# A change to a kernel

A Trainium2 kernel in Tile for eight cores. Each change is traced through the code before it is run; then its result is given, and at the end why.

## The inputs

From the reference program:

~~~python
D_MODEL = 1024
BATCH = 1
SEQ = 1024
DEPTH = 1
PLE_DIM = 256
NORM_EPS = 1e-6
S5_WIDTH = 512
S5_GROUP = 16
S5_GROUPS = S5_WIDTH // S5_GROUP
S5_STATE = 64
S5_DT_MIN = 1e-3
S5_DT_MAX = 1e-1
LRU_WIDTH = 1280
LRU_HEADS = 10
LRU_HEAD_DIM = LRU_WIDTH // LRU_HEADS
LRU_C = 8.0
CONV_WIDTH = 4
IN_SPLITS = (
    S5_WIDTH,
    2 * S5_WIDTH,
    2 * S5_WIDTH + LRU_WIDTH,
    2 * S5_WIDTH + 2 * LRU_WIDTH,
    2 * S5_WIDTH + 2 * LRU_WIDTH + D_MODEL,
)
IN_COLS = 2 * S5_WIDTH + 2 * LRU_WIDTH + 2 * D_MODEL
kernel_name = 'hybrid_s5_rglru_gated_parallel'
~~~

The reference program's inputs, by name, type and shape, before any split over the cores:

~~~text
x: bfloat16 [1, 1024, 1024]
p: bfloat16 [1, 1, 1024, 256]
g_pre: bfloat16 [1, 1024]
w_in: bfloat16 [1, 1024, 5632]
s5_a_re: bfloat16 [1, 32, 64]
s5_a_im: bfloat16 [1, 32, 64]
s5_log_dt: bfloat16 [1, 32]
s5_b_re: bfloat16 [1, 32, 64, 16]
s5_b_im: bfloat16 [1, 32, 64, 16]
s5_c_re: bfloat16 [1, 32, 16, 64]
s5_c_im: bfloat16 [1, 32, 16, 64]
s5_d: bfloat16 [1, 512]
w_glu: bfloat16 [1, 512, 1024]
w_bs: bfloat16 [1, 512, 1024]
conv_w: bfloat16 [1, 4, 1280]
conv_b: bfloat16 [1, 1280]
lru_w_a: bfloat16 [1, 10, 128, 128]
lru_b_a: bfloat16 [1, 1280]
lru_w_x: bfloat16 [1, 10, 128, 128]
lru_b_x: bfloat16 [1, 1280]
lru_lambda: bfloat16 [1, 1280]
w_bl: bfloat16 [1, 1280, 1024]
w_out: bfloat16 [1, 1024, 1024]
g_post: bfloat16 [1, 1024]
w_ple: bfloat16 [1, 256, 1024]
w_ple_gate: bfloat16 [1, 1024, 1024]
~~~

## The kernel

This version passes the check below.

~~~python
import math
from concourse import bass, mybir
from concourse.libnrt import PhysicalAddress, get_dma_mask_from_physical, logical_to_physical_core_id
from concourse.masks import make_identity
AF = mybir.ActivationFunctionType
OP = mybir.AluOpType
BF = mybir.dt.bfloat16
F32 = mybir.dt.float32
I32 = mybir.dt.int32
EPS = 1e-6
ALL = [list(range(8))]
def input_shard_spec():
    A = ("core_a", "core_b", "hbm")
    return {
        "x": (None, A, None),
        "p": (None, None, A, None),
        "s5_a_re": (None, A, None),
        "s5_a_im": (None, A, None),
        "s5_log_dt": (None, A),
        "s5_b_re": (None, A, None, None),
        "s5_b_im": (None, A, None, None),
        "s5_c_re": (None, A, None, None),
        "s5_c_im": (None, A, None, None),
        "s5_d": (None, A),
    }
def kernel(tc, ins, outs):
    nc = tc.nc
    V, S, G, PE, SP = nc.vector, nc.scalar, nc.gpsimd, nc.tensor, nc.sync
    with (
        tc.sbuf_pool(name="sb", bufs=1) as sb,
        tc.psum_pool(name="ps", bufs=1) as pp,
        tc.manual_schedule(),
    ):
        def T(shape, dt, name, **kw):
            return sb.tile(shape, dt, name=name, **kw)
        def mm(name):
            return pp.tile([128, 512], F32, name=name, tag="mm", bufs=4)
        def tp(shape, dt, name):
            return pp.tile(shape, dt, name=name, tag="tp", bufs=1)
        def TS(o, i, s1, s2, o0, o1=None, eng=None):
            if o1 is None:
                (eng or V).tensor_scalar(out=o, in0=i, scalar1=s1, scalar2=None, op0=o0)
            else:
                (eng or V).tensor_scalar(out=o, in0=i, scalar1=s1, scalar2=s2, op0=o0, op1=o1)
        def TT(o, a, b, op, eng=None):
            (eng or V).tensor_tensor(out=o, in0=a, in1=b, op=op)
        def STT(o, a, s, b, o0, o1, **kw):
            V.scalar_tensor_tensor(out=o, in0=a, scalar=s, in1=b, op0=o0, op1=o1, **kw)
        def t4(name, shape=(128, 4), dt=F32):
            return T(list(shape), dt, name)
        def bcast_last(ap, n):
            return ap.unsqueeze(len(ap.shape)).broadcast_to([*ap.shape, n])
        xo = T([128, 1024], BF, "xo")
        SP.dma_start(out=xo[:], in_=ins["x"][0])
        rows = T([32, 128], BF, "rows")
        S.dma_start(out=rows[0:8, :], in_=ins["g_pre"][0].rearrange("(k p) -> k p", p=128))
        one1 = T([128, 1], F32, "one1")
        V.memset(one1[:], 1.0)
        hT = [T([128, 9, 512], BF, f"hT{j}", tag=f"big{j}") for j in range(2)]
        for j in range(2):
            V.memset(hT[j][:, 0, :].rearrange("p (k i) -> p k i", k=4)[:, :, 125:128], 0.0)
        pv = V.partition_id()
        qv = nc.s_assert_within(V.snap(pv & 3), 0, 3)
        gv4 = nc.s_assert_within(V.snap((pv >> 2) * 4), 0, 4)
        pv8 = nc.s_assert_within(pv, 0, 7)
        vheads = (
            nc.s_assert_within(V.snap(pv + (pv >> 2)), 0, 8),
            nc.s_assert_within(V.snap((pv >> 2) * 5 + 4), 0, 9),
        )
        dmy = T([128, 1], F32, "dmy", bufs=2)
        S.activation(dmy[:], one1[:], AF.Sqrt)
        idb = T([128, 128], BF, "idb")
        make_identity(nc, idb[:])
        ioi = T([128, 137], I32, "ioi", tag="ioi")
        G.iota(ioi[:, 0:9], pattern=[[1, 9]], base=0, channel_multiplier=0)
        G.iota(ioi[:, 9:137], pattern=[[8, 128]], base=0, channel_multiplier=0)
        iof = T([128, 137], F32, "iof", tag="iof")
        G.tensor_copy(iof[:], ioi[:])
        pid = SP.partition_id()
        h0 = nc.s_assert_within(SP.snap(pid + (pid >> 2)), 0, 8)
        he_ = nc.s_assert_within(SP.snap((pid >> 2) * 5 + 4), 0, 9)
        heads = (h0, he_)
        wsb = T([128, 8, 896], BF, "wsb", tag="wsb")
        def wload(c0, n, start):
            SP.dma_start(
                out=wsb[:, :, c0:c0 + n],
                in_=ins["w_in"][0, :, bass.ds(start, n)].rearrange("(k p) n -> p k n", p=128),
            )
        wload(0, 64, pid * 64)
        wload(64, 64, pid * 64 + 512)
        wload(128, 128, h0 * 128 + 1024)
        lrow = T([80, 128], BF, "lrow")
        SP.dma_start(out=lrow[0:40, :], in_=ins["conv_w"][0].rearrange("t (h d) -> (t h) d", d=128))
        for i, nm in enumerate(("conv_b", "lru_b_a", "lru_b_x", "lru_lambda")):
            SP.dma_start(out=lrow[40 + 10 * i:50 + 10 * i, :], in_=ins[nm][0].rearrange("(h d) -> h d", d=128))
        srow = T([9, 64], BF, "srow")
        cnl = T([64, 2, 64], BF, "cnl")
        bst = T([128, 2, 4, 16], BF, "bst")
        ldt = T([128, 4], BF, "ldt")
        G.dma_start(out=ldt[:], in_=ins["s5_log_dt"][0:1, :].broadcast_to([128, 4]))
        G.dma_start(out=srow[0:4, :], in_=ins["s5_a_re"][0])
        G.dma_start(out=srow[4:8, :], in_=ins["s5_a_im"][0])
        G.dma_start(out=srow[8:9, :], in_=ins["s5_d"][0:1, :])
        hcc = tc.collective(replica_groups=ALL, shared_outs=[t[:] for t in hT], sems=2)
        cc = hcc.__enter__()
        G.dma_start(out=cnl[:, 0, :], in_=ins["s5_c_re"][0].rearrange("g c n -> (g c) n"))
        G.dma_start(out=cnl[:, 1, :], in_=ins["s5_c_im"][0].rearrange("g c n -> (g c) n"))
        sgn = T([128, 1], F32, "sgn")
        V.memset(sgn[0:64], 1.0)
        V.memset(sgn[64:128], -1.0)
        TWO_PI = 6.283185
        hpi = T([128, 1], F32, "hpi")
        V.memset(hpi[:], TWO_PI / 4)
        u2 = T([128, 1026], BF, "u2", tag="u2")
        V.memset(u2[64:128, 0:1], 0.0)
        lxp = T([128, 1028], BF, "lxp", tag="lxp")
        V.memset(lxp[:, 0:3], 0.0)
        Sx = T([128, 4, 132], BF, "Sx")
        V.memset(Sx[:, :, 0:1], 0.0)
        AE = T([128, 4, 128], F32, "AE")
        V.memset(AE[:, :, 0:1], 0.0)
        cy = T([128, 4], F32, "cy")
        V.memset(cy[:], 0.0)
        Xp = T([128, 8, 320], BF, "Xp", tag="Xp")
        gpt = tp([128, 8], BF, "gpt")
        PE.transpose(gpt[:], rows[0:8, :], idb[0:8, 0:8])
        gpre = T([128, 8], F32, "gpre")
        junk = T([128, 1024], BF, "junk", tag="mj")
        ss = T([128, 2], F32, "ss")
        S.activation(junk[:, 0:512], xo[:, 0:512], AF.Square, scale=1.0 / 32, accum_out=ss[:, 0:1])
        STT(junk[:, 512:1024], xo[:, 512:1024], 1.0 / 1024, xo[:, 512:1024], OP.mult, OP.mult, accum_out=ss[:, 1:2])
        ve = T([128, 1], F32, "ve")
        STT(ve[:], ss[:, 0:1], EPS, ss[:, 1:2], OP.add, OP.add)
        sq = T([128, 1], F32, "sq")
        S.activation(sq[:], ve[:], AF.Sqrt)
        rstd = T([128, 1], F32, "rstd")
        V.reciprocal(rstd[:], sq[:])
        V.tensor_copy(gpre[:], gpt[:])
        hn = T([128, 1024], BF, "hn", tag="hn")
        hown = [T([128, 4, 128], BF, f"hown{j}", tag=f"hown{j}") for j in range(2)]
        hpss = []
        for j in range(2):
            cs = slice(j * 512, j * 512 + 512)
            TS(hn[:, cs], xo[:, cs], rstd[:], None, OP.mult)
            hps = pp.tile([128, 4, 128], BF, name="hps", tag="y", bufs=2)
            for k in range(4):
                PE.transpose(hps[:, k, :], hn[:, j * 512 + k * 128:j * 512 + k * 128 + 128], idb[:])
            hpss.append(hps)
        for j in range(2):
            TT(hown[j][:], hpss[j][:], bcast_last(gpre[:, 4 * j:4 * j + 4], 128), OP.mult)
        def send(cc, i, dst, src, **pat):
            inc = cc.remote_dma_broadcast_einops(dst, src, remote_sem=cc.sems[i], **pat)
            cc.wait_inc(cc.sems[i], inc, acquire=[dst])
        for j in range(2):
            send(cc, j, hT[j][:, 1:9, :], hown[j][:].rearrange("p k i -> p (k i)"), repeat="R p f -> S p R f")
        hcc.__exit__(None, None, None)
        for hf in range(2):
            G.dma_start(out=bst[hf * 64:hf * 64 + 64, 0], in_=ins["s5_b_re"][0].rearrange("g n c -> n g c"))
            G.dma_start(out=bst[hf * 64:hf * 64 + 64, 1], in_=ins["s5_b_im"][0].rearrange("g n c -> n g c"))
        V.tensor_copy(wsb[0:1, 0, 256:257], hown[1][0:1, 0, 0:1])
        V.tensor_copy(wsb[0:1, 0, 384:640:128], hown[1][0:1, 0, 0:2])
        V.tensor_copy(wsb[0:1, 0, 640:641], hown[1][0:1, 0, 0:1])
        wload(256, 128, he_ * 128 + 1024)
        wload(640, 256, pid * 256 + 3584)
        wa = T([128, 2, 128], BF, "wa")
        wx = T([128, 2, 128], BF, "wx")
        V.tensor_copy(wa[0:1, :, 0], hown[1][0:1, 0, 0:2])
        V.tensor_copy(wx[0:1, :, 0], hown[1][0:1, 0, 0:2])
        for u in range(2):
            SP.dma_start(out=wa[:, u, :], in_=ins["lru_w_a"][0, bass.ds(heads[u], 1)].rearrange("u i j -> i (u j)"))
            SP.dma_start(out=wx[:, u, :], in_=ins["lru_w_x"][0, bass.ds(heads[u], 1)].rearrange("u i j -> i (u j)"))
        wload(384, 128, h0 * 128 + 2304)
        wload(512, 128, he_ * 128 + 2304)
        Vp = T([128, 9, 320], BF, "Vp")
        G.memset(Vp[:], 0.0)
        Xq = T([128, 4, 576], BF, "Xq")
        dt_ = t4("dt_")
        S.activation(dt_[:], ldt[:], AF.Exp)
        spp = tp([64, 9], BF, "spp")
        PE.transpose(spp[:], srow[:], idb[0:9, 0:9])
        spar = T([128, 9], F32, "spar")
        V.tensor_copy(spar[0:64], spp[:])
        V.tensor_copy(spar[64:128], spp[:])
        warm = mm("warm")
        for _ in range(4):
            PE.matmul(warm[:], lhsT=hn[:, 896:1024], rhs=hn[:, 0:512], start=True, stop=True)
        are, aim, dsk = spar[:, 0:4], spar[:, 4:8], spar[0:64, 8:9]
        zr, zi = t4("zr"), t4("zi")
        TT(zi[:], aim, dt_[:], OP.mult)
        TT(zr[:], are, dt_[:], OP.mult)
        MAGIC = 12582912.0
        fr, kq = t4("fr"), t4("kq")
        TS(fr[:], zi[:], 1.0 / (2 * math.pi), None, OP.mult)
        TS(kq[:], fr[:], MAGIC, None, OP.add)
        STT(fr[:], kq[:], MAGIC, fr[:], OP.subtract, OP.subtract)
        EE = t4("EE", (128, 9, 4))
        TT(EE[:], bcast_last(iof[:, 0:9], 4), zr[:].unsqueeze(1).broadcast_to([128, 9, 4]), OP.mult)
        frs = t4("frs")
        TS(frs[:], fr[:], sgn[:], None, OP.mult)
        th = t4("th")
        S.activation(th[:], zr[:], AF.Tanh, scale=0.5)
        S.activation(EE[:], EE[:], AF.Exp)
        S.activation(AE[:, :, 1:128], bcast_last(EE[:, 8, :], 127), AF.Copy)
        qq = T([128, 548], F32, "qq", tag="z1")
        qp = qq[:, 0:36].rearrange("p (m g) -> p m g", g=4)
        TT(qp, bcast_last(iof[:, 0:9], 4), fr[:].unsqueeze(1).broadcast_to([128, 9, 4]), OP.mult)
        TT(
            qq[:, 36:548].rearrange("p (g b) -> p g b", g=4),
            iof[:, 9:137].unsqueeze(1).broadcast_to([128, 4, 128]), bcast_last(frs[:], 128), OP.mult,
        )
        lps = pp.tile([128, 80], BF, name="lps", tag="S", bufs=1)
        PE.transpose(lps[:], lrow[:], idb[0:80, 0:80])
        lpar = T([128, 8, 2], F32, "lpar")
        for u in range(2):
            V.tensor_copy(lpar[:, :, u:u + 1], lps[:].rearrange("p (i h) -> p i h", h=10)[:, :, bass.ds(vheads[u], 1)])
        lam = lpar[:, 7, :]
        nab = T([128, 2], F32, "nab")
        STT(nab[:], lam, -1.0, lam, OP.mult, OP.min)
        cps = tp([64, 2, 64], BF, "cps")
        for j in range(2):
            PE.transpose(cps[:, j, :], cnl[:, j, :], idb[0:64, 0:64])
        for _ in range(7):
            PE.matmul(warm[:], lhsT=hn[:, 896:1024], rhs=hn[:, 0:512], start=True, stop=True)
        pq = PE.partition_id()
        q2 = nc.s_assert_within(PE.snap((pq & 3) * 2), 0, 6)
        q21 = nc.s_assert_within(PE.snap((pq & 3) * 2 + 1), 1, 7)
        ws = T([128, 548], F32, "ws", tag="z2")
        wc = T([128, 548], F32, "wc", tag="z3")
        TS(ws[:], qq[:], MAGIC, None, OP.add)
        TS(wc[:], qq[:], 0.25, MAGIC, OP.add, OP.add)
        STT(ws[:], ws[:], MAGIC, qq[:], OP.subtract, OP.subtract)
        STT(wc[:], wc[:], MAGIC, qq[:], OP.subtract, OP.subtract)
        cc_ = T([128, 2, 4, 16], F32, "cc_")
        for hf in range(2):
            S.activation(cc_[hf * 64:hf * 64 + 64].rearrange("p a g c -> p a (g c)"), cps[:], AF.Copy)
        bb_ = bst
        hba = T([128, 2, 2], F32, "hba")
        TS(hba[:], lpar[:, 5:7, :], 0.5, None, OP.mult, eng=G)
        rl = T([128, 2], F32, "rl")
        TS(rl[:], lam, -1.0, 0.0, OP.mult, OP.max, eng=G)
        ee = T([128, 2], F32, "ee")
        S.activation(ee[:], nab[:], AF.Exp)
        uu = T([128, 2], F32, "uu")
        TS(uu[:], ee[:], 1.0, None, OP.add, eng=G)
        den = T([128, 2], F32, "den")
        TS(den[:], uu[:], 1.0, 1e-30, OP.subtract, OP.max, eng=G)
        is1 = T([128, 2], F32, "is1")
        TS(is1[:], uu[:], 1.0, None, OP.is_equal, eng=G)
        TT(is1[:], is1[:], ee[:], OP.mult, G)
        dn, dn2 = t4("dn"), t4("dn2")
        TT(dn[:], are, are, OP.mult)
        TT(dn2[:], aim, aim, OP.mult)
        om = t4("om")
        TS(om[:], th[:], -1.0, 1.0, OP.mult, OP.add)
        TT(dn[:], dn[:], dn2[:], OP.add)
        V.reciprocal(om[:], om[:])
        V.reciprocal(dn[:], dn[:])
        em = t4("em")
        STT(em[:], th[:], 2.0, om[:], OP.mult, OP.mult)
        sn_, cs_ = T([128, 548], F32, "sn_"), T([128, 548], F32, "cs_")
        sh = t4("sh")
        S.activation(sh[:], ws[:, 4:8], AF.Sin, scale=TWO_PI / 2)
        S.activation(sn_[:], ws[:], AF.Sin, scale=TWO_PI)
        S.activation(cs_[:], wc[:], AF.Sin, scale=-TWO_PI, bias=hpi[:])
        lu = T([128, 2], F32, "lu")
        S.activation(lu[:], uu[:], AF.Ln)
        zer = T([128, 256], BF, "zer")
        V.memset(zer[:], 0.0)
        swp = T([128, 128], BF, "swp", tag="swp")
        V.tensor_copy(swp[:, 0:64], idb[:, 64:128])
        V.tensor_copy(swp[:, 64:128], idb[:, 0:64])
        V.memset(Xp[:], 0.0)
        V.reciprocal(den[:], den[:])
        G.memset(Xq[:], 0.0)
        TT(lu[:], lu[:], ee[:], OP.mult, G)
        TT(lu[:], lu[:], den[:], OP.mult, G)
        TT(lu[:], lu[:], is1[:], OP.add, G)
        sp4 = T([128, 2], F32, "sp4")
        TT(sp4[:], lu[:], rl[:], OP.add, G)
        TS(sp4[:], sp4[:], 4.0, None, OP.mult, eng=G)
        nsp4 = T([128, 2], F32, "nsp4")
        TS(nsp4[:], sp4[:], -1.0, None, OP.mult, eng=G)
        dmy0 = T([128, 1], F32, "dmy0")
        S.activation(dmy0[:], one1[:], AF.Tanh)
        Ct = cs_[:, 36:548].rearrange("p (g b) -> p g b", g=4)
        Dt = sn_[:, 36:548].rearrange("p (g b) -> p g b", g=4)
        wglu = T([128, 4, 1024], BF, "wglu")
        wbs = T([128, 4, 1024], BF, "wbs")
        wbl = T([128, 10, 1024], BF, "wbl")
        wo = T([128, 8, 1024], BF, "wo")
        po = T([128, 256], BF, "po")
        gpost = T([128, 1024], BF, "gpost")
        for t in (wglu, wbs, wbl, wo):
            G.tensor_copy(t[0:1, 0::2, 0], hT[1][0:1, 1, 0:t.shape[1] // 2])
        G.tensor_copy(gpost[0:1, 0:1], hT[1][0:1, 1, 0:1])
        SP.dma_start(out=po[:], in_=ins["p"][0, 0])
        for t, nm, nk in ((wglu, "w_glu", 4), (wbs, "w_bs", 4), (wbl, "w_bl", 10), (wo, "w_out", 8)):
            for k in range(0, nk, 2):
                SP.dma_start(out=t[:, k:k + 2], in_=ins[nm][0, k * 128:(k + 2) * 128, :].rearrange("(k p) n -> p k n", p=128))
        SP.dma_start(out=gpost[:], in_=ins["g_post"][0:1, :].broadcast_to([128, 1024]))
        a2s = T([128, 1024], BF, "a2s", tag="a2s")
        a2l = T([128, 1024], BF, "a2l", tag="mj")
        a2g = T([128, 8, 2, 128], BF, "a2g")
        a2e = T([128, 256], BF, "a2e", tag="iof")
        ens = T([128, 2], F32, "ens")
        r2s = T([128, 8, 128], BF, "r2s")
        r2l = T([128, 8, 128], BF, "r2l")
        r2g = T([128, 8, 2, 128], BF, "r2g")
        r2e = T([128, 8, 256], BF, "r2e")
        rns = T([128, 8, 2], F32, "rns")
        def proj_part(ps, c0, h, ks):
            for k in ks:
                PE.matmul(
                    ps[:], lhsT=wsb[:, k, c0:c0 + 128],
                    rhs=hT[k // 4][:, 1 + 4 * h:5 + 4 * h, (k % 4) * 128:(k % 4) * 128 + 128],
                    start=(k == 0), stop=(k == 7),
                )
        def proj(c0, h, name):
            ps = mm(name)
            proj_part(ps, c0, h, range(8))
            return ps
        def quarter(ps, c0, off, fresh):
            for k in range(8):
                PE.matmul(
                    ps[:, off:off + 256], lhsT=wsb[:, k, c0:c0 + 128],
                    rhs=hT[k // 4][:, bass.ds(q21, 2), (k % 4) * 128:(k % 4) * 128 + 128],
                    start=(fresh and k == 0), stop=(k == 7), skip_group_check=True,
                )
        first = {}
        for ks in (range(4), range(4, 8)):
            for c0, h in ((0, 0), (0, 1), (128, 0), (128, 1)):
                if (c0, h) not in first:
                    first[c0, h] = mm("pf")
                proj_part(first[c0, h], c0, h, ks)
        cm = t4("cm")
        STT(cm[:], sh[:], -2.0, sh[:], OP.mult, OP.mult)
        PR, PI = t4("PR", (128, 9, 4)), t4("PI", (128, 9, 4))
        TT(PI[:], EE[:], sn_[:, 0:36].rearrange("p (m g) -> p m g", g=4), OP.mult)
        am = t4("am", (128, 2, 4))
        TT(am[:, 0, :], em[:], cm[:], OP.mult)
        TT(PR[:], EE[:], cs_[:, 0:36].rearrange("p (m g) -> p m g", g=4), OP.mult)
        TT(am[:, 0, :], am[:, 0, :], em[:], OP.add)
        V.tensor_copy(am[:, 1, :], PI[:, 1, :])
        TT(am[:, 0, :], am[:, 0, :], cm[:], OP.add)
        c1, c2 = t4("c1", (128, 8, 4)), t4("c2", (128, 8, 4))
        d1, d2 = t4("d1", (128, 9, 4)), t4("d2", (128, 9, 4))
        V.tensor_copy(d1[0:64], PR[0:64])
        TS(d1[64:128], PI[64:128], -1.0, None, OP.mult)
        TS(d2[0:64], PI[0:64], -1.0, None, OP.mult)
        TS(d2[64:128], PR[64:128], -1.0, None, OP.mult)
        f1, f2, f3, f4 = [T([128, 9, 4, 16], F32, f"f{i}", tag="a", bufs=4) for i in range(4)]
        def over_p(t, n):
            return t.unsqueeze(1).broadcast_to([128, n, 4, 16])
        TT(f3[:], bcast_last(d1[:], 16), over_p(cc_[:, 0], 9), OP.mult, G)
        TT(f4[:], bcast_last(d2[:], 16), over_p(cc_[:, 1], 9), OP.mult, G)
        TT(Vp[:].rearrange("q p (g c) -> q p g c", g=4)[:, :, :, 0:16], f3[:], f4[:], OP.add, G)
        zz = t4("zz", (128, 2, 4))
        zt1, zt2 = t4("zt1"), t4("zt2")
        TT(zz[:, 0, :], am[:, 0, :], are, OP.mult)
        TT(zt1[:], am[:, 1, :], aim, OP.mult)
        TT(zz[:, 1, :], am[:, 1, :], are, OP.mult)
        TT(zt2[:], am[:, 0, :], aim, OP.mult)
        TT(zz[:, 0, :], zz[:, 0, :], zt1[:], OP.add)
        TT(zz[:, 1, :], zz[:, 1, :], zt2[:], OP.subtract)
        TT(zz[:], zz[:], dn[:].unsqueeze(1).broadcast_to([128, 2, 4]), OP.mult)
        V.tensor_copy(c1[0:64], PR[0:64, 0:8, :])
        V.tensor_copy(c1[64:128], PI[64:128, 0:8, :])
        TS(c2[0:64], PI[0:64, 0:8, :], -1.0, None, OP.mult)
        V.tensor_copy(c2[64:128], PR[64:128, 0:8, :])
        bR, bI = t4("bR", (128, 4, 16)), t4("bI", (128, 4, 16))
        b1, b2, b3, b4 = [t4(f"b{i}", (128, 4, 16)) for i in range(4)]
        zrb, zib = bcast_last(zz[:, 0, :], 16), bcast_last(zz[:, 1, :], 16)
        TT(b1[:], zrb, bb_[:, 0], OP.mult)
        TT(b2[:], zib, bb_[:, 1], OP.mult)
        TT(b3[:], zrb, bb_[:, 1], OP.mult)
        TT(b4[:], zib, bb_[:, 0], OP.mult)
        TT(bR[:], b1[:], b2[:], OP.subtract)
        TT(bI[:], b3[:], b4[:], OP.add)
        dgw = T([128, 8, 128], BF, "dgw")
        for j in range(8):
            TS(dgw[:, j, :], idb[:], lpar[:, j % 4, j // 4:j // 4 + 1], None, OP.mult)
        xcc = tc.collective(
            replica_groups=ALL, shared_outs=[rns[:], r2g[:], r2e[:], r2s[:], r2l[:]], sems=5
        )
        cc = xcc.__enter__()
        def t0(h):
            ps = first[0, h]
            c0 = h * 512
            S.activation(u2[0:64, c0:c0 + 512], ps[0:64, :], AF.Copy)
            V.tensor_copy(u2[64:128, c0 + 1:c0 + 513], u2[0:64, c0:c0 + 512])
            tg = T([128, 512], BF, "tg", tag="tA", bufs=2)
            S.activation(tg[64:128, :], ps[64:128, :], AF.Tanh, scale=0.5)
            STT(a2s[64:128, c0:c0 + 512], tg[64:128, :], 1.0, ps[64:128, :], OP.add, OP.mult)
        def lx(h):
            S.activation(lxp[:, 3 + h * 512:515 + h * 512], first[128, h][:], AF.Copy)
        m2t = T([128, 1280], BF, "m2")
        cvt = T([128, 1280], BF, "cvt")
        hh = T([128, 1024], BF, "hh", tag="hh")
        hp = T([128, 2, 256], BF, "hp")
        lxe = T([128, 260], BF, "lxe", tag="ioi")
        kept = {}
        SEG = {(0, 0): (0, 512), (0, 1): (512, 512), (1, 0): (1024, 256)}
        def conv(u, h):
            o, n = SEG[u, h]
            src, c0 = (lxp, h * 512) if u == 0 else (lxe, 0)
            pc = mm("pc")
            for k in range(4):
                PE.matmul(pc[:, 0:n], lhsT=dgw[:, u * 4 + k, :], rhs=src[:, c0 + k:c0 + k + n], start=(k == 0), stop=(k == 3))
            if u == 0:
                TS(cvt[:, o:o + n], pc[:, 0:n], lpar[:, 4, u:u + 1], None, OP.add)
            else:
                S.activation(cvt[:, o:o + n], pc[:, 0:n], AF.Identity, bias=lpar[:, 4, u:u + 1])
        def gates(u, h):
            o, n = SEG[u, h]
            c = cvt[:, o:o + n]
            pr = mm("pr")
            PE.matmul(pr[:, 0:n], lhsT=wa[:, u, :], rhs=c, start=True, stop=True)
            pi = mm("pi")
            PE.matmul(pi[:, 0:n], lhsT=wx[:, u, :], rhs=c, start=True, stop=True)
            thr = T([128, 512], F32, "thr", bufs=3)
            S.activation(thr[:, 0:n], pr[:, 0:n], AF.Tanh, scale=0.5, bias=hba[:, 0, u:u + 1])
            thi = T([128, 512], BF, "thi", bufs=2)
            S.activation(thi[:, 0:n], pi[:, 0:n], AF.Tanh, scale=0.5, bias=hba[:, 1, u:u + 1])
            gx = T([128, 512], BF, "gx", tag="gx", bufs=3)
            STT(gx[:, 0:n], thi[:, 0:n], 1.0, c, OP.add, OP.mult)
            kept[u, h] = (thr, gx)
        def gates2(u, h):
            o, n = SEG[u, h]
            thr, gx = kept[u, h]
            a = T([128, 512], F32, "a", tag="a", bufs=4)
            S.activation(a[:, 0:n], thr[:, 0:n], AF.Exp, scale=nsp4[:, u:u + 1], bias=nsp4[:, u:u + 1])
            t = T([128, 512], BF, "t", tag="t", bufs=2)
            S.activation(t[:, 0:n], thr[:, 0:n], AF.Tanh, scale=sp4[:, u:u + 1], bias=sp4[:, u:u + 1])
            aa = T([128, 512], BF, "aa", bufs=2)
            TT(aa[:, 0:n], a[:, 0:n], a[:, 0:n], OP.mult, G)
            kept[u, h] = (a, gx)
            kept["aat", u, h] = (aa, t)
        def gates3(u, h):
            o, n = SEG[u, h]
            aa, t = kept["aat", u, h]
            STT(m2t[:, o:o + n], aa[:, 0:n], 1.0, t[:, 0:n], OP.add, OP.mult)
        def bmul(u, h):
            o, n = SEG[u, h]
            a, gx = kept[u, h]
            b = T([128, 512], BF, "b", bufs=2)
            TT(b[:, 0:n], gx[:, 0:n], m2t[:, o:o + n], OP.mult)
            return a, b
        def scan0(h):
            a, b = bmul(0, h)
            c0 = h * 512
            V.tensor_tensor_scan(
                out=hh[:, c0:c0 + 512], data0=a[:], data1=b[:],
                initial=0.0 if h == 0 else hh[:, c0 - 1:c0], op0=OP.mult, op1=OP.add,
            )
        def scan_e():
            a, b = bmul(1, 0)
            V.tensor_tensor_scan(
                out=hp[:, 0, :], data0=a[:, 0:256], data1=b[:, 0:256], initial=0.0, op0=OP.mult, op1=OP.add
            )
            V.tensor_tensor_scan(
                out=hp[:, 1, :], data0=a[:, 0:256], data1=zer[:], initial=1.0, op0=OP.mult, op1=OP.add
            )
            V.tensor_copy(ens[:], hp[:, :, 255])
            send(cc, 0, rns[:].rearrange("p r e -> p r e"), ens[:], repeat="R p f -> S p R f")
        sgs = {}
        def carry_e():
            e4 = T([128, 4, 2], F32, "e4")
            V.tensor_copy(e4[:], rns[:, bass.ds(gv4, 4), :])
            V.tensor_copy(cy[:, 1:2], e4[:, 0, 0:1])
            STT(cy[:, 2:3], e4[:, 1, 1:2], cy[:, 1:2], e4[:, 1, 0:1], OP.mult, OP.add)
            STT(cy[:, 3:4], e4[:, 2, 1:2], cy[:, 2:3], e4[:, 2, 0:1], OP.mult, OP.add)
            cyo = T([128, 1], F32, "cyo")
            V.tensor_copy(cyo[:], cy[:, bass.ds(qv, 1)])
            hx = T([128, 256], BF, "hx", tag="hown1")
            STT(hx[:], hp[:, 1, :], cyo[:], hp[:, 0, :], OP.mult, OP.add)
            TT(a2e[:], hx[:], sgs[1, 0][:, 0:256], OP.mult)
            send(cc, 2, r2e[:], a2e[:], repeat="R p f -> S p R f")
        def mgate(w, h):
            ps = proj(640 + 128 * w, h, "p3")
            S.activation(
                a2g[:, 4 * h:4 * h + 4, w, :], ps[:].rearrange("p (s i) -> p s i", i=128), AF.Tanh, scale=0.5
            )
        def lgate(u, h):
            n = SEG[u, h][1]
            if u == 0:
                ps = proj(384, h, "p2")
            else:
                ps = kept["p2e"]
            tl = T([128, 512], BF, "tl", tag="tA", bufs=2)
            S.activation(tl[:, 0:n], ps[:, 0:n], AF.Tanh, scale=0.5)
            sg = T([128, 512], BF, "sg", tag="sg", bufs=3)
            STT(sg[:, 0:n], tl[:, 0:n], 1.0, ps[:, 0:n], OP.add, OP.mult)
            sgs[u, h] = sg
        WX = T([128, 4, 4, 128], BF, "WX", tag="WX")
        KT = T([128, 4, 64], BF, "KT")
        def s5_x():
            TT(f1[:, 0:8], bcast_last(c1[:], 16), over_p(bR[:], 8), OP.mult)
            TT(f2[:, 0:8], bcast_last(c2[:], 16), over_p(bI[:], 8), OP.mult)
            TT(Xp[:].rearrange("q p (g c) -> q p g c", g=4)[:, :, :, 0:16], f1[:, 0:8], f2[:, 0:8], OP.add)
            for hf in range(2):
                S.activation(
                    Xq[:].rearrange("q m (g c) -> q m g c", g=4)[:, :, :, hf * 64:hf * 64 + 16],
                    Xp[:, hf:8:2, :].rearrange("q p (g c) -> q p g c", g=4)[:, :, :, 0:16], AF.Copy,
                )
        def s5_xt(g):
            xps = pp.tile([128, 4, 128], BF, name="xps", tag="y", bufs=2)
            for m in range(4):
                PE.transpose(xps[:, m, :], Xq[:, 3 - m, 128 * g:128 * g + 128], idb[:])
            V.tensor_copy(WX[:, g], xps[:])
        def s5_taps():
            kps = tp([64, 8, 64], F32, "kps")
            for g in range(4):
                PE.matmul(kps[:], lhsT=Xp[:, 0, 64 * g:64 * g + 64], rhs=Vp[:, 0:8, 64 * g:64 * g + 64], start=(g == 0), stop=(g == 3))
            return kps
        def s5_taps2(kps):
            STT(KT[0:64, 0, :], idb[0:64, 0:64], dsk, kps[:, 0, :], OP.mult, OP.add)
            V.tensor_copy(KT[0:64, 1:4, :], kps[:, 2:8:2, :])
            V.tensor_copy(KT[64:128, :, :], kps[:, 1:8:2, :])
        t0(0)
        t0(1)
        lx(0)
        lx(1)
        s5_x()
        pe_ = mm("lxE")
        for k in range(8):
            PE.matmul(
                pe_[:, 0:3], lhsT=wsb[:, k, 256:384],
                rhs=hT[k // 4][:, bass.ds(q2, 1), (k % 4) * 128 + 125:(k % 4) * 128 + 128],
                start=(k == 0), stop=(k == 7), skip_group_check=True,
            )
        quarter(pe_, 256, 3, False)
        S.activation(lxe[:, 0:259], pe_[:, 0:259], AF.Copy)
        conv(0, 0)
        conv(0, 1)
        mgate(0, 0)
        s5_xt(0)
        s5_xt(1)
        conv(1, 0)
        gates(0, 0)
        s5_xt(2)
        s5_xt(3)
        gates(0, 1)
        Sps = pp.tile([128, 4, 128], F32, name="Sps", tag="S", bufs=1)
        for g in range(4):
            for m in range(4):
                PE.matmul(Sps[:, g, :], lhsT=WX[:, g, m, :], rhs=u2[:, 2 * m + 1:2 * m + 1 + 1017:8], start=(g == 0 and m == 0), stop=(m == 3), skip_group_check=True)
        Sb = T([128, 512], BF, "Sb", tag="Sb")
        Sb3 = Sb[:].rearrange("p (g b) -> p g b", g=4)
        V.tensor_copy(Sb3, Sps[:])
        gates(1, 0)
        yps = [pp.tile([64, 4, 128], F32, name=f"yps{i}", tag="y", bufs=2) for i in range(2)]
        z1 = T([128, 4, 128], F32, "z1", tag="z1")
        z2 = T([128, 4, 128], F32, "z2", tag="z2")
        z3 = T([128, 4, 128], F32, "z3", tag="z3")
        zt = T([128, 4, 128], BF, "zt", tag="zt")
        kept["p2e"] = mm("p2e")
        quarter(kept["p2e"], 512, 0, True)
        TT(z1[:], Ct, Sb3, OP.mult, G)
        Sw = mm("Sw")
        PE.matmul(Sw[:], lhsT=swp[:], rhs=Sb[:], start=True, stop=True)
        TT(z2[:], Dt, Sw[:].rearrange("p (g b) -> p g b", g=4), OP.mult)
        gates2(0, 0)
        TT(z1[:], z1[:], z2[:], OP.add)
        V.tensor_tensor_scan(
            out=zt[:].rearrange("p g b -> p (g b)"), data0=AE[:].rearrange("p g b -> p (g b)"),
            data1=z1[:].rearrange("p g b -> p (g b)"), initial=0.0, op0=OP.mult, op1=OP.add,
        )
        gates2(0, 1)
        gates2(1, 0)
        kps = s5_taps()
        gates3(0, 0)
        gates3(0, 1)
        mgate(0, 1)
        s5_taps2(kps)
        Zw = mm("Zw")
        PE.matmul(Zw[:], lhsT=swp[:], rhs=zt[:].rearrange("p g b -> p (g b)"), start=True, stop=True)
        TT(z3[:], Ct, zt[:], OP.mult, G)
        TT(z2[:], Dt, Zw[:].rearrange("p (g b) -> p g b", g=4), OP.mult)
        TT(Sx[:, :, 1:129], z3[:], z2[:], OP.subtract)
        gates3(1, 0)
        lgate(1, 0)
        mgate(1, 0)
        S.activation(m2t[:], m2t[:], AF.Sqrt, scale=0.25)
        scan_e()
        for j in range(8):
            o = yps[j // 4][:, j % 4, :]
            for m in range(j // 2 + 1):
                st = j - 2 * m
                if 2 * m + 1 <= j:
                    PE.matmul(o, lhsT=KT[:, m, :], rhs=u2[:, st:st + 1017:8], start=(m == 0 and j % 4 == 0), stop=False, skip_group_check=True)
                else:
                    PE.matmul(o, lhsT=KT[0:64, m, :], rhs=u2[0:64, st:st + 1017:8], start=(m == 0 and j % 4 == 0), stop=False, skip_group_check=True)
        for j in range(8):
            o = yps[j // 4][:, j % 4, :]
            for g in range(4):
                PE.matmul(o, lhsT=Vp[:, j + 1, 64 * g:64 * g + 64], rhs=Sx[:, g, 0:128], start=False, stop=(g == 3), skip_group_check=True)
        for i in range(2):
            S.activation(
                a2s[0:64, :].rearrange("p (b j) -> p j b", j=8)[:, i * 4:i * 4 + 4], yps[i][:], AF.Gelu_apprx_tanh,
            )
        send(cc, 3, r2s[:], a2s[:].rearrange("p (s i) -> p s i", i=128), rearrange="R p S f -> S p R f")
        scan0(0)
        scan0(1)
        lgate(0, 0)
        TT(a2l[:, 0:512], sgs[0, 0][:], hh[:, 0:512], OP.mult)
        carry_e()
        lgate(0, 1)
        TT(a2l[:, 512:1024], sgs[0, 1][:], hh[:, 512:1024], OP.mult)
        send(cc, 4, r2l[:], a2l[:].rearrange("p (s i) -> p s i", i=128), rearrange="R p S f -> S p R f")
        gy = T([128, 4, 128], BF, "gy", tag="zt")
        sgl = T([128, 4, 128], BF, "sgl", tag="Sb")
        r2s4 = r2s[:].rearrange("p (m e) t -> p m e t", e=2)
        S.activation(gy[0:64], r2s4[0:64, :, 0, :], AF.Copy)
        S.activation(gy[64:128], r2s4[0:64, :, 1, :], AF.Copy)
        V.tensor_copy(sgl[0:64], r2s4[64:128, :, 0, :])
        V.tensor_copy(sgl[64:128], r2s4[64:128, :, 1, :])
        mgate(1, 1)
        send(
            cc, 1, r2g[:].rearrange("p r u t -> p r (u t)"), a2g[:].rearrange("p r u t -> p r (u t)"),
            rearrange="R p S f -> S p R f",
        )
        xcc.__exit__(None, None, None)
        wpl = T([128, 2, 1024], BF, "wpl", tag="Xp")
        SP.dma_start(out=wpl[:], in_=ins["w_ple"][0].rearrange("(k p) n -> p k n", p=128))
        wpg = T([128, 8, 1024], BF, "wpg", tag="wsb")
        G.tensor_copy(wpg[0:1, 0::2, 0], r2l[0:1, 0, 0:4])
        for k in range(0, 8, 2):
            SP.dma_start(
                out=wpg[:, k:k + 2],
                in_=ins["w_ple_gate"][0, k * 128:(k + 2) * 128, :].rearrange("(k p) n -> p k n", p=128),
            )
        gat = [T([128, 8, 512], BF, f"gat{n}", tag=f"big{n}") for n in range(2)]
        pts = tp([128, 2, 128], BF, "pts")
        for k in range(2):
            PE.transpose(pts[:, k, :], po[:, k * 128:(k + 1) * 128], idb[:])
        pT = T([128, 2, 128], BF, "pT")
        V.tensor_copy(pT[:], pts[:])
        pa, pb_ = mm("pa"), mm("pb")
        for half, dst in ((1, pb_), (0, pa)):
            for m in range(4):
                for k in range(4):
                    PE.matmul(
                        dst[:, m * 128:m * 128 + 128],
                        lhsT=wglu[:, k, half * 512 + m * 128:half * 512 + m * 128 + 128], rhs=gy[:, k, :],
                        start=(k == 0), stop=(k == 3),
                    )
        tb = T([128, 512], BF, "tb", tag="tA", bufs=2)
        S.activation(tb[:], pb_[:], AF.Tanh, scale=0.5)
        V.tensor_scalar(out=dmy[:], in0=tb[:, 0:1], scalar1=0.0, scalar2=1.0, op0=OP.mult, op1=OP.add)
        dmy2 = T([128, 1], F32, "dmy2")
        S.activation(dmy2[:], dmy[:], AF.Sqrt)
        ys = T([128, 4, 128], BF, "ys", tag="hown0")
        ya = T([128, 512], BF, "ya", tag="tB", bufs=2)
        STT(ya[:], tb[:], 1.0, pa[:], OP.add, OP.mult)
        TT(ys[:].rearrange("p m t -> p (m t)"), ya[:], sgl[:].rearrange("p m t -> p (m t)"), OP.mult)
        ple = T([128, 1024], BF, "ple", tag="WX")
        for n in range(2):
            ps = mm("pple")
            for k in range(2):
                PE.matmul(ps[:], lhsT=pT[:, k, :], rhs=wpl[:, k, n * 512:n * 512 + 512], start=(k == 0), stop=(k == 1))
            S.activation(ple[:, n * 512:n * 512 + 512], ps[:], AF.Copy, scale=0.5)
        le = T([128, 2, 1, 128], BF, "le")
        V.tensor_copy(le[:], r2e[:].rearrange("p (g q) (b t) -> p g (q b) t", g=2, b=2)[:, :, bass.ds(pv8, 1), :])
        gts = r2g[:].rearrange("p r u t -> p (r u) t")
        m1s = []
        for n in range(2):
            zs = mm("zs")
            for m in range(4):
                for k in range(4):
                    PE.matmul(
                        zs[:, m * 128:m * 128 + 128], lhsT=wbs[:, k, n * 512 + m * 128:n * 512 + m * 128 + 128],
                        rhs=ys[:, k, :], start=(k == 0), stop=(k == 3),
                    )
            m1_ = T([128, 4, 128], BF, "m1_", tag="t", bufs=2)
            STT(m1_[:], gts[:, n * 4:n * 4 + 4, :], 1.0, zs[:].rearrange("p (m t) -> p m t", t=128), OP.add, OP.mult)
            m1s.append(m1_)
        ltile = {}
        for gq in range(2):
            for m in range(4):
                ltile[5 * gq + m] = r2l[:, 4 * gq + m, :]
            ltile[5 * gq + 4] = le[:, gq, 0, :]
        korder = [4, 9, 0, 1, 2, 3, 5, 6, 7, 8]
        mg = T([128, 8, 128], BF, "mg", tag="lxp")
        for n in range(2):
            zl = mm("zl")
            for m in range(4):
                for k in korder:
                    PE.matmul(
                        zl[:, m * 128:m * 128 + 128], lhsT=wbl[:, k, n * 512 + m * 128:n * 512 + m * 128 + 128],
                        rhs=ltile[k], start=(k == 4), stop=(k == 8),
                    )
            m2_ = T([128, 4, 128], BF, "m2_", tag="gx", bufs=3)
            STT(m2_[:], gts[:, 8 + n * 4:12 + n * 4, :], 1.0, zl[:].rearrange("p (m t) -> p m t", t=128), OP.add, OP.mult)
            STT(mg[:, n * 4:n * 4 + 4, :], m1s[n][:], 0.5, m2_[:], OP.mult, OP.add)
        xT = [pp.tile([128, 4, 128], F32, name="xT", tag="y", bufs=2) for _ in range(2)]
        OC = (slice(0, 512), slice(512, 768), slice(768, 1024))
        ot = [mm(f"ot{i}")[:, 0:c.stop - c.start] for i, c in enumerate(OC)]
        sso = T([128, 3], F32, "sso")
        for i, cs in enumerate(OC):
            for k in range(4):
                PE.matmul(ot[i], lhsT=mg[:, k, :], rhs=wo[:, k, cs], start=(k == 0), stop=False)
        junk = T([128, 1024], BF, "junk2", tag="mj")
        og = T([128, 1024], BF, "og", tag="u2")
        for i, cs in enumerate(OC):
            for k in range(4, 8):
                PE.matmul(ot[i], lhsT=mg[:, k, :], rhs=wo[:, k, cs], start=False, stop=(k == 7))
            S.activation(junk[:, cs], ot[i], AF.Square, scale=1.0 / 32, accum_out=sso[:, i:i + 1])
        for n in range(2):
            for k in range(4):
                c = n * 512 + k * 128
                PE.matmul(xT[n][:, k, :], lhsT=xo[:, c:c + 128], rhs=idb[:], start=(k == 0), stop=False, skip_group_check=True)
        warm2 = mm("warm2")
        for _ in range(4):
            PE.matmul(warm2[:], lhsT=mg[:, 0, :], rhs=wo[:, 0, 0:512], start=True, stop=True)
        vo = T([128, 1], F32, "vo")
        TT(og[:, OC[0]], ot[0], gpost[:, OC[0]], OP.mult)
        STT(vo[:], sso[:, 0:1], 16 * EPS, sso[:, 1:2], OP.add, OP.add)
        S.activation(vo[:], sso[:, 2:3], AF.Sqrt, bias=vo[:])
        TT(og[:, OC[1]], ot[1], gpost[:, OC[1]], OP.mult)
        ro = T([128, 1], F32, "ro")
        V.reciprocal(ro[:], vo[:])
        dro = T([128, 128], BF, "dro", tag="swp")
        TS(dro[:], idb[:], ro[:], None, OP.mult)
        TT(og[:, OC[2]], ot[2], gpost[:, OC[2]], OP.mult)
        x1 = T([128, 1024], BF, "x1", tag="hn")
        x1T = T([128, 8, 128], BF, "x1T", tag="hh")
        for n in range(2):
            for k in range(4):
                c = n * 512 + k * 128
                PE.matmul(xT[n][:, k, :], lhsT=og[:, c:c + 128], rhs=dro[:], start=False, stop=(k == 3), skip_group_check=True)
        S.activation(x1T[:, 0:4, :], xT[0][:], AF.Copy)
        V.tensor_copy(x1T[:, 4:8, :], xT[1][:])
        dmy3 = T([128, 1], F32, "dmy3")
        S.activation(dmy3[:], one1[:], AF.Tanh)
        fin = T([128, 1024], BF, "fin", tag="a2s")
        orow = outs[0][0].rearrange("(r i) d -> i r d", i=128)
        NP, W = 4, 256
        with tc.collective(
            replica_groups=ALL, shared_outs=[t[:] for t in gat], sems=NP, alternate_barrier_sems=True
        ) as cc:
            for n in range(NP):
                cs = slice(n * W, n * W + W)
                pg = mm("pg")
                for k in range(8):
                    PE.matmul(pg[:, 0:W], lhsT=x1T[:, k, :], rhs=wpg[:, k, cs], start=(k == 0), stop=(k == 7))
                if n < 2:
                    c2 = slice(n * 512, n * 512 + 512)
                    STT(x1[:, c2], og[:, c2], ro[:], xo[:, c2], OP.mult, OP.add)
                tg2 = T([128, W], BF, "tg2", tag="tA", bufs=2)
                S.activation(tg2[:], pg[:, 0:W], AF.Tanh, scale=0.5)
                f_ = T([128, W], BF, "f_", tag="tB", bufs=2)
                STT(f_[:], tg2[:], 1.0, ple[:, cs], OP.add, OP.mult)
                TT(fin[:, cs], f_[:], x1[:, cs], OP.add)
            for arm in tc.SwitchCoreId([mybir.EngineType.Pool, mybir.EngineType.SP], n=128):
                r = arm.logical % 8
                node = arm.node_id_4
                def phys(rank):
                    return logical_to_physical_core_id(arm.logical - r + rank, node)
                to = PhysicalAddress.from_phys(phys(0), node_id=node)
                if r == 0:
                    cc.wait_entry_barrier(synchronizes=[])
                    total = sum(get_dma_mask_from_physical(phys(k), phys(0)).bit_count() for k in range(1, 8))
                for n in range(NP):
                    cs = slice(n * W, n * W + W)
                    g = gat[n // 2][:, :, n % 2 * W:n % 2 * W + W]
                    if r == 0:
                        cc.wait_inc(cc.sems[n], total, acquire=[g])
                        SP.dma_start(out=orow[:, 0, cs], in_=fin[:, cs])
                        SP.dma_start(out=orow[:, 1:8, cs], in_=g[:, 1:8, :])
                    else:
                        cc.remote_dma(
                            g[:, r, :], fin[:, cs], remote_sem=cc.sems[n], pid=to.pnc, routing_id=to.rid,
                            dma_engine_mask=get_dma_mask_from_physical(phys(r), phys(0)),
                        )
~~~

## The check

Each version is built for the chip and then run in the instruction-level simulator with its race detector on. The run must end, and the outputs must be finite and agree with the reference within bounds. A version can fail by a data race, a semaphore race, a deadlock, NaN or inf, wrong values, a read of memory that it has not written, or a refusal by the build. The simulator fills memory that was never written with NaN and refuses most reads of bytes that still belong to an earlier tile. Tile gives a tile its slot at its first write; tiles of one tag take their slots in the order in which the code first writes them, while other ready work may be reordered; a deadlock over slots is found when the kernel is built.

## Change 1, to the kernel above

~~~diff
--- before.py
+++ after.py
@@ -111,8 +111,7 @@
         TWO_PI = 6.283185
         hpi = T([128, 1], F32, "hpi")
         V.memset(hpi[:], TWO_PI / 4)
-        u2 = T([128, 1026], BF, "u2", tag="u2")
-        V.memset(u2[64:128, 0:1], 0.0)
+        u2 = T([128, 4, 128], BF, "u2")
         lxp = T([128, 1028], BF, "lxp", tag="lxp")
         V.memset(lxp[:, 0:3], 0.0)
         Sx = T([128, 4, 132], BF, "Sx")
@@ -171,7 +170,7 @@
             SP.dma_start(out=wx[:, u, :], in_=ins["lru_w_x"][0, bass.ds(heads[u], 1)].rearrange("u i j -> i (u j)"))
         wload(384, 128, h0 * 128 + 2304)
         wload(512, 128, he_ * 128 + 2304)
-        Vp = T([128, 9, 320], BF, "Vp")
+        Vp = T([128, 2368], BF, "Vp")
         G.memset(Vp[:], 0.0)
         Xq = T([128, 4, 576], BF, "Xq")
         dt_ = t4("dt_")
@@ -353,7 +352,7 @@
             return t.unsqueeze(1).broadcast_to([128, n, 4, 16])
         TT(f3[:], bcast_last(d1[:], 16), over_p(cc_[:, 0], 9), OP.mult, G)
         TT(f4[:], bcast_last(d2[:], 16), over_p(cc_[:, 1], 9), OP.mult, G)
-        TT(Vp[:].rearrange("q p (g c) -> q p g c", g=4)[:, :, :, 0:16], f3[:], f4[:], OP.add, G)
+        TT(Vp[:].rearrange("q (g r) -> q g r", g=4)[:, :, 0:576].rearrange("q g (p c) -> q p g c", c=64)[:, :, :, 0:16], f3[:], f4[:], OP.add, G)
         zz = t4("zz", (128, 2, 4))
         zt1, zt2 = t4("zt1"), t4("zt2")
         TT(zz[:, 0, :], am[:, 0, :], are, OP.mult)
@@ -367,18 +366,6 @@
         V.tensor_copy(c1[64:128], PI[64:128, 0:8, :])
         TS(c2[0:64], PI[0:64, 0:8, :], -1.0, None, OP.mult)
         V.tensor_copy(c2[64:128], PR[64:128, 0:8, :])
-        bR, bI = t4("bR", (128, 4, 16)), t4("bI", (128, 4, 16))
-        b1, b2, b3, b4 = [t4(f"b{i}", (128, 4, 16)) for i in range(4)]
-        zrb, zib = bcast_last(zz[:, 0, :], 16), bcast_last(zz[:, 1, :], 16)
-        TT(b1[:], zrb, bb_[:, 0], OP.mult)
-        TT(b2[:], zib, bb_[:, 1], OP.mult)
-        TT(b3[:], zrb, bb_[:, 1], OP.mult)
-        TT(b4[:], zib, bb_[:, 0], OP.mult)
-        TT(bR[:], b1[:], b2[:], OP.subtract)
-        TT(bI[:], b3[:], b4[:], OP.add)
-        dgw = T([128, 8, 128], BF, "dgw")
-        for j in range(8):
-            TS(dgw[:, j, :], idb[:], lpar[:, j % 4, j // 4:j // 4 + 1], None, OP.mult)
         xcc = tc.collective(
             replica_groups=ALL, shared_outs=[rns[:], r2g[:], r2e[:], r2s[:], r2l[:]], sems=5
         )
@@ -386,15 +373,16 @@
         def t0(h):
             ps = first[0, h]
             c0 = h * 512
-            S.activation(u2[0:64, c0:c0 + 512], ps[0:64, :], AF.Copy)
-            V.tensor_copy(u2[64:128, c0 + 1:c0 + 513], u2[0:64, c0:c0 + 512])
+            steps = ps[0:64, :].rearrange("p (b m e) -> p e m b", m=4, e=2)
+            S.activation(u2[0:64, :, 64 * h:64 * h + 64], steps[:, 1], AF.Copy)
+            S.activation(u2[64:128, :, 64 * h:64 * h + 64], steps[:, 0], AF.Copy)
             tg = T([128, 512], BF, "tg", tag="tA", bufs=2)
             S.activation(tg[64:128, :], ps[64:128, :], AF.Tanh, scale=0.5)
             STT(a2s[64:128, c0:c0 + 512], tg[64:128, :], 1.0, ps[64:128, :], OP.add, OP.mult)
         def lx(h):
             S.activation(lxp[:, 3 + h * 512:515 + h * 512], first[128, h][:], AF.Copy)
         m2t = T([128, 1280], BF, "m2")
-        cvt = T([128, 1280], BF, "cvt")
+        cvt = T([128, 1280], BF, "cvt", tag="cvt")
         hh = T([128, 1024], BF, "hh", tag="hh")
         hp = T([128, 2, 256], BF, "hp")
         lxe = T([128, 260], BF, "lxe", tag="ioi")
@@ -492,7 +480,8 @@
             STT(sg[:, 0:n], tl[:, 0:n], 1.0, ps[:, 0:n], OP.add, OP.mult)
             sgs[u, h] = sg
         WX = T([128, 4, 4, 128], BF, "WX", tag="WX")
-        KT = T([128, 4, 64], BF, "KT")
+        KT = T([128, 4, 128], BF, "KT")
+        V.memset(KT[0:64, 0, 0:64], 0.0)
         def s5_x():
             TT(f1[:, 0:8], bcast_last(c1[:], 16), over_p(bR[:], 8), OP.mult)
             TT(f2[:, 0:8], bcast_last(c2[:], 16), over_p(bI[:], 8), OP.mult)
@@ -510,16 +499,31 @@
         def s5_taps():
             kps = tp([64, 8, 64], F32, "kps")
             for g in range(4):
-                PE.matmul(kps[:], lhsT=Xp[:, 0, 64 * g:64 * g + 64], rhs=Vp[:, 0:8, 64 * g:64 * g + 64], start=(g == 0), stop=(g == 3))
+                PE.matmul(kps[:], lhsT=Xp[:, 0, 64 * g:64 * g + 64], rhs=Vp[:, 576 * g:576 * g + 512], start=(g == 0), stop=(g == 3))
             return kps
         def s5_taps2(kps):
-            STT(KT[0:64, 0, :], idb[0:64, 0:64], dsk, kps[:, 0, :], OP.mult, OP.add)
-            V.tensor_copy(KT[0:64, 1:4, :], kps[:, 2:8:2, :])
-            V.tensor_copy(KT[64:128, :, :], kps[:, 1:8:2, :])
+            STT(KT[0:64, 0, 64:128], idb[0:64, 0:64], dsk, kps[:, 0, :], OP.mult, OP.add)
+            STT(KT[64:128, 0, 0:64], idb[0:64, 0:64], dsk, kps[:, 0, :], OP.mult, OP.add)
+            V.tensor_copy(KT[0:64, 1:4, 64:128], kps[:, 2:8:2, :])
+            V.tensor_copy(KT[64:128, 1:4, 0:64], kps[:, 2:8:2, :])
+            S.activation(KT[0:64, 1:4, 0:64], kps[:, 1:7:2, :], AF.Copy)
+            S.activation(KT[64:128, :, 64:128], kps[:, 1:8:2, :], AF.Copy)
         t0(0)
         t0(1)
         lx(0)
         lx(1)
+        dgw = T([128, 8, 128], BF, "dgw")
+        for j in range(8):
+            TS(dgw[:, j, :], idb[:], lpar[:, j % 4, j // 4:j // 4 + 1], None, OP.mult)
+        bR, bI = t4("bR", (128, 4, 16)), t4("bI", (128, 4, 16))
+        b1, b2, b3, b4 = [t4(f"b{i}", (128, 4, 16)) for i in range(4)]
+        zrb, zib = bcast_last(zz[:, 0, :], 16), bcast_last(zz[:, 1, :], 16)
+        TT(b1[:], zrb, bb_[:, 0], OP.mult)
+        TT(b2[:], zib, bb_[:, 1], OP.mult)
+        TT(b3[:], zrb, bb_[:, 1], OP.mult)
+        TT(b4[:], zib, bb_[:, 0], OP.mult)
+        TT(bR[:], b1[:], b2[:], OP.subtract)
+        TT(bI[:], b3[:], b4[:], OP.add)
         s5_x()
         pe_ = mm("lxE")
         for k in range(8):
@@ -543,12 +547,12 @@
         Sps = pp.tile([128, 4, 128], F32, name="Sps", tag="S", bufs=1)
         for g in range(4):
             for m in range(4):
-                PE.matmul(Sps[:, g, :], lhsT=WX[:, g, m, :], rhs=u2[:, 2 * m + 1:2 * m + 1 + 1017:8], start=(g == 0 and m == 0), stop=(m == 3), skip_group_check=True)
+                PE.matmul(Sps[:, g, :], lhsT=WX[:, g, m, :], rhs=u2[:, m, :], start=(g == 0 and m == 0), stop=(m == 3), skip_group_check=True)
         Sb = T([128, 512], BF, "Sb", tag="Sb")
         Sb3 = Sb[:].rearrange("p (g b) -> p g b", g=4)
         V.tensor_copy(Sb3, Sps[:])
         gates(1, 0)
-        yps = [pp.tile([64, 4, 128], F32, name=f"yps{i}", tag="y", bufs=2) for i in range(2)]
+        yps = pp.tile([128, 4, 128], F32, name="yps", tag="y", bufs=2)
         z1 = T([128, 4, 128], F32, "z1", tag="z1")
         z2 = T([128, 4, 128], F32, "z2", tag="z2")
         z3 = T([128, 4, 128], F32, "z3", tag="z3")
@@ -582,21 +586,18 @@
         mgate(1, 0)
         S.activation(m2t[:], m2t[:], AF.Sqrt, scale=0.25)
         scan_e()
-        for j in range(8):
-            o = yps[j // 4][:, j % 4, :]
-            for m in range(j // 2 + 1):
-                st = j - 2 * m
-                if 2 * m + 1 <= j:
-                    PE.matmul(o, lhsT=KT[:, m, :], rhs=u2[:, st:st + 1017:8], start=(m == 0 and j % 4 == 0), stop=False, skip_group_check=True)
-                else:
-                    PE.matmul(o, lhsT=KT[0:64, m, :], rhs=u2[0:64, st:st + 1017:8], start=(m == 0 and j % 4 == 0), stop=False, skip_group_check=True)
-        for j in range(8):
-            o = yps[j // 4][:, j % 4, :]
+        for i in range(4):
+            for m in range(i + 1):
+                PE.matmul(yps[:, i, :], lhsT=KT[:, m, :], rhs=u2[:, i - m, :], start=(i == 0), stop=False, skip_group_check=True)
+        for i in range(4):
             for g in range(4):
-                PE.matmul(o, lhsT=Vp[:, j + 1, 64 * g:64 * g + 64], rhs=Sx[:, g, 0:128], start=False, stop=(g == 3), skip_group_check=True)
-        for i in range(2):
+                PE.matmul(
+                    yps[:, i, :], lhsT=Vp[:, 576 * g + 128 * i + 64:576 * g + 128 * i + 192], rhs=Sx[:, g, 0:128],
+                    start=False, stop=(g == 3), skip_group_check=True,
+                )
+        for e in range(2):
             S.activation(
-                a2s[0:64, :].rearrange("p (b j) -> p j b", j=8)[:, i * 4:i * 4 + 4], yps[i][:], AF.Gelu_apprx_tanh,
+                a2s[0:64, :].rearrange("p (b i e) -> p e i b", i=4, e=2)[:, e], yps[64 * e:64 * e + 64], AF.Gelu_apprx_tanh,
             )
         send(cc, 3, r2s[:], a2s[:].rearrange("p (s i) -> p s i", i=128), rearrange="R p S f -> S p R f")
         scan0(0)
@@ -700,7 +701,7 @@
             for k in range(4):
                 PE.matmul(ot[i], lhsT=mg[:, k, :], rhs=wo[:, k, cs], start=(k == 0), stop=False)
         junk = T([128, 1024], BF, "junk2", tag="mj")
-        og = T([128, 1024], BF, "og", tag="u2")
+        og = T([128, 1024], BF, "og", tag="cvt")
         for i, cs in enumerate(OC):
             for k in range(4, 8):
                 PE.matmul(ot[i], lhsT=mg[:, k, :], rhs=wo[:, k, cs], start=False, stop=(k == 7))
@@ -730,6 +731,9 @@
                 PE.matmul(xT[n][:, k, :], lhsT=og[:, c:c + 128], rhs=dro[:], start=False, stop=(k == 3), skip_group_check=True)
         S.activation(x1T[:, 0:4, :], xT[0][:], AF.Copy)
         V.tensor_copy(x1T[:, 4:8, :], xT[1][:])
+        for n in range(2):
+            c2 = slice(n * 512, n * 512 + 512)
+            STT(x1[:, c2], og[:, c2], ro[:], xo[:, c2], OP.mult, OP.add)
         dmy3 = T([128, 1], F32, "dmy3")
         S.activation(dmy3[:], one1[:], AF.Tanh)
         fin = T([128, 1024], BF, "fin", tag="a2s")
@@ -743,9 +747,6 @@
                 pg = mm("pg")
                 for k in range(8):
                     PE.matmul(pg[:, 0:W], lhsT=x1T[:, k, :], rhs=wpg[:, k, cs], start=(k == 0), stop=(k == 7))
-                if n < 2:
-                    c2 = slice(n * 512, n * 512 + 512)
-                    STT(x1[:, c2], og[:, c2], ro[:], xo[:, c2], OP.mult, OP.add)
                 tg2 = T([128, W], BF, "tg2", tag="tA", bufs=2)
                 S.activation(tg2[:], pg[:, 0:W], AF.Tanh, scale=0.5)
                 f_ = T([128, W], BF, "f_", tag="tB", bufs=2)
~~~

### Trace

1. Hunks in order.
 - `u2` becomes `[128, 4, 128]`; its memset goes, and so does its shared tag.
 - `Vp` becomes flat `[128, 2368]`. Its memset stays, and the write into it gets a new view.
 - The `bR`/`bI`/`b1..b4`/`dgw` blocks move from before `xcc` to after `lx(1)`.
 - `t0` writes `u2` with two ScalarE copies from PSUM.
 - `cvt` gets the explicit tag "cvt".
 - `KT` becomes `[128, 4, 128]` with a memset of one block. `s5_taps` and `s5_taps2` are rewritten, two of the fills on ScalarE.
 - The `Sps` rhs becomes `u2[:, m, :]`.
 - `yps` becomes one `[128, 4, 128]` PSUM tile instead of two of 64 rows. The output loops and the Gelu are rewritten.
 - `og` moves from tag "u2" to tag "cvt".
 - The two `x1` STTs move ahead of the final collective.

2. `u2` contents. `steps = ps[0:64, :].rearrange("p (b m e) -> p e m b", m=4, e=2)` gives 512 = 64·4·2, so `steps[:, 1]` is [64, 4, 64] and holds column 8b+2m+1. It goes to `u2[0:64, :, 64h:64h+64]`, also [64, 4, 64]. Rows 0-63 therefore hold time 8b+2m+1, and rows 64-127 hold 8b+2m. With h=0 covering b 0..63 and h=1 covering b 64..127, are all 128 columns of each m written in both halves? Yes, so nothing unwritten is left, and the old zero column has no reader. A ScalarE copy from PSUM rows 0-63 to SBUF rows 64-127 starts at quadrants 0 and 2. Each side takes its partitions from its own dim 0, so the form is legal.

3. `Sps`. The old rhs at start 2m+1, step 8, gave u[8b+2m+1] in the low rows and, because the high rows were shifted by one, u[8b+2m] there. The new `u2[:, m, :]` gives exactly those two values, so `WX` needs no change and gets none.

4. `Vp` write. 2368/4 = 592 = r; `[:, :, 0:576]` split with c=64 gives p=9. The element for (p, g, c) lands at 592g+64p+c with c<16. The operand is [128, 9, 4, 16], the same shape as `f3` and `f4`. `G.memset(Vp[:], 0.0)` covers the whole tile first.

5. `Vp` reads. A window for group g and step p starts at 576g+64p. The written block sits at offset 592g−576g = 16g in it, so g=0,1,2,3 land at 0,16,32,48. The old layout had 80g−64g = 16g, the same placement. Does one group's block reach another's window? For g=3 the last element is 1776+512+15 = 2303, which is 1728+575, the final column of its own range. For g=0 the last is 527, below 576. Group 1 begins at 592, above 576. No mixing occurs, and the top read is 2304, inside 2368.

6. `s5_taps`: rhs `Vp[:, 576*g:576*g+512]` is p=0..7 by 64 columns contiguous, streaming in the order of `kps[:]` [64, 8, 64]. Both sides have 512 columns. The shapes differ in rank only, as in `proj_part`, where a 2-D output takes a 3-D rhs. One bank, with start on g=0 only.

7. `KT`, derived from time. For output 8b+2i+e with input block i−m, the low rows are at 2(i−m)+1 and the high rows at 2(i−m).
 - e=0 has lags 2m−1 (low) and 2m (high).
 - e=1 has lags 2m (low) and 2m+1 (high).
 - Low, columns 0:64: m=0 is lag −1, zeroed by `V.memset(KT[0:64, 0, 0:64], 0.0)`. m=1..3 come from `kps[:, 1:7:2]` = taps 1,3,5.
 - High, columns 0:64: tap 0 plus D at m=0, then `kps[:, 2:8:2]` = 2,4,6.
 - Low, columns 64:128: tap 0 plus D, then 2,4,6.
 - High, columns 64:128: `kps[:, 1:8:2]` = 1,3,5,7.
 All eight blocks per row half are filled, and every lag agrees.

8. Legality of the `KT` fills. `STT(KT[64:128, 0, 0:64], idb[0:64, 0:64], dsk, kps[:, 0, :], ...)` has one PSUM input. Its SBUF input and pointer scalar both start at partition 0, and only the output starts at 64. The Trainium skill forbids two PSUM tensor inputs and warns about SBUF inputs in different quadrants; neither is present. VectorE and ScalarE both read the `kps` bank. Could they collide there? The Trainium skill's PSUM page makes two readers on one bank and quadrant an error, but Tile orders any same-bank pair of two engines on one tensor. The `KT` matmuls depend on both writers through the tile.

9. Output accumulation. i=0: m=0, `start=True`, writing columns 0..127 of all four quadrants and clearing the bank's bits. i=1: m=0 finds clear bits at columns 128..255 and overwrites; m=1 adds. i=2 has three matmuls, and i=3 has m=0..3 with `u2[:, 3..0, :]`. Is `start=(i == 0)` ever true twice? At i=0 `range(1)` gives one trip only. The second loop adds with `start=False`; its lhsT starts at 576g+128i+64, so columns 0:64 are p=2i+1 and 64:128 are p=2i+2. The old code used `Vp[:, j + 1]` with j=2i+e, the same indices. At i=3, p reaches 8, inside 9.

10. Gelu: `yps[64*e:64*e+64]` is [64, 4, 128], and the output view "p e i b" at e maps to column 8b+2i+e, shape [64, 4, 128]. The two writes cover all of `a2s[0:64]` before `send(cc, 3, ...)`. One "y" tile fewer leaves the two-slot order hps, hps, xps×4, yps, xT, xT. Each holder's readers come before the next write that needs its slot, so no cycle forms.

11. Moved block. `dgw` is first read in `conv(0, 0)` and `bR`/`bI` in `s5_x()`, both called after the new place; the functions resolve the names when called. Inputs `zz`, `bb_`, `lpar` and `idb` are written earlier. On VectorE the block now sits behind the `t0` STTs, which wait on ScalarE and PE work that needs neither `dgw` nor `bR`. That order is safe.

12. `og` in `cvt`'s slot: 2048 bytes against 2560. The last `cvt` readers are in `gates(1, 0)`: the two matmuls and the `gx` STT. `og` is first written after the output projection, so the release does not wait on anything later. Space falls: `Vp` loses 1024 bytes and `u2` about 1 KiB, while `KT` gains 512.

13. `x1`: both halves are computed from `og`, `ro` and `xo`, all written before. Its tag "hn" was last read by the early warm matmuls. The rebinding of `c2` comes after `s5_x()` has used the tile of that name. `TT(fin[:, cs], f_[:], x1[:, cs])` reads only written columns.

14. Weighing: no fault was found in indices, order, slots or legality. The riskiest new access is the 128-wide `KT` matmul, whose acausal block would be garbage if unset; the line `V.memset(KT[0:64, 0, 0:64], 0.0)` closes it. The shared-bank accumulation in `yps` is closed by `start=(i == 0)` with its single trip. The forecast is that the version passes.

Verdict before the run: it passes the check (chance of passing: 90 in 100).

### Result

The version passed the check.

## Why change 1 passed

A near version was refused by the build:

~~~text
AssertionError: matmul: the stationary operand (lhsT) lowers to [[2880, 128], [320, 2], [1, 64]], which must be a [K, M] pattern with exactly one free dimension (got 3 dims including the partition dim); slice or rearrange lhsT so its free dims merge (the compiler back end: "RHS AP can only have one free dimension")
~~~

From that version to this one:

~~~diff
--- before.py
+++ after.py
@@ -171,5 +171,5 @@
         wload(384, 128, h0 * 128 + 2304)
         wload(512, 128, he_ * 128 + 2304)
-        Vp = T([128, 9, 320], BF, "Vp")
+        Vp = T([128, 2368], BF, "Vp")
         G.memset(Vp[:], 0.0)
         Xq = T([128, 4, 576], BF, "Xq")
@@ -353,5 +353,5 @@
         TT(f3[:], bcast_last(d1[:], 16), over_p(cc_[:, 0], 9), OP.mult, G)
         TT(f4[:], bcast_last(d2[:], 16), over_p(cc_[:, 1], 9), OP.mult, G)
-        TT(Vp[:].rearrange("q p (g c) -> q p g c", g=4)[:, :, :, 0:16], f3[:], f4[:], OP.add, G)
+        TT(Vp[:].rearrange("q (g r) -> q g r", g=4)[:, :, 0:576].rearrange("q g (p c) -> q p g c", c=64)[:, :, :, 0:16], f3[:], f4[:], OP.add, G)
         zz = t4("zz", (128, 2, 4))
         zt1, zt2 = t4("zt1"), t4("zt2")
@@ -500,5 +500,5 @@
             kps = tp([64, 8, 64], F32, "kps")
             for g in range(4):
-                PE.matmul(kps[:], lhsT=Xp[:, 0, 64 * g:64 * g + 64], rhs=Vp[:, 0:8, 64 * g:64 * g + 64], start=(g == 0), stop=(g == 3))
+                PE.matmul(kps[:], lhsT=Xp[:, 0, 64 * g:64 * g + 64], rhs=Vp[:, 576 * g:576 * g + 512], start=(g == 0), stop=(g == 3))
             return kps
         def s5_taps2(kps):
@@ -593,5 +593,5 @@
             for g in range(4):
                 PE.matmul(
-                    yps[:, i, :], lhsT=Vp[:, 2 * i + 1:2 * i + 3, 64 * g:64 * g + 64], rhs=Sx[:, g, 0:128],
+                    yps[:, i, :], lhsT=Vp[:, 576 * g + 128 * i + 64:576 * g + 128 * i + 192], rhs=Sx[:, g, 0:128],
                     start=False, stop=(g == 3), skip_group_check=True,
                 )
~~~

The merged output loop needs a stationary operand covering two adjacent taps: steps 2i+1 and 2i+2, 64 columns each, 128 in all. The rule comes from the message: `lhsT` must be a [K, M] pattern "with exactly one free dimension". In the near version `Vp` was `[128, 9, 320]`, and `Vp[:, 2 * i + 1:2 * i + 3, 64 * g:64 * g + 64]` lowered to `[[2880, 128], [320, 2], [1, 64]]`. Steps lie 320 apart there, so the two 64-column runs cannot merge, and the build refused it.

Here the flat `Vp` puts a group's nine steps 64 apart in a window of 576. `Vp[:, 576 * g + 128 * i + 64:576 * g + 128 * i + 192]` is therefore one contiguous run of 128. Its largest end is 1728 + 384 + 192 = 2304, within 2368.

The write must still shift group g by 16g inside its window. It does: groups start 592 apart, and 592g − 576g = 16g, as 80g − 64g = 16g did before. For g=3 the last written column is 1776 + 512 + 15 = 2303, the last one in the window. `s5_taps` reads `576 * g:576 * g + 512`, steps 0 to 7, to match.

The kernel before the change took one step at a time, `Vp[:, j + 1, 64 * g:64 * g + 64]`, which already has one free dimension.

The trace in hindsight. The forecast was right. Steps 4, 5 and 9 decided it: they place the writes at 592g+64p+c, the windows at 576g, and the `lhsT` of the second loop at 576g+128i+64, with p reaching 8. Those figures recount correctly. Yet of that `lhsT` step 9 checked only which taps the window holds. It never asked whether a 128-wide stationary operand over two steps has one free dimension, which is why the flat layout exists; step 6 mentioned rank only for the moving operand and output. The pass settles that the build accepts the merged `KT` and `Vp` operands, the quadrant-crossing copies of steps 2 and 8, and the tag orders of steps 10 and 12. Behaviour on the chip is not run.

To carry over. When a change widens a matmul's stationary operand to span several rows of a tile, write out its step and count pairs and check that the free dimensions merge into one; then check that the re-laid writer and every other reader use the same offsets.
